# A change to a kernel

A Trainium2 kernel in raw Bass for eight cores. Each change is traced through the code before it is run; then its result is given, and at the end why.

## The inputs

From the reference program:

~~~python
D_MODEL = 1024
BATCH = 1
SEQ = 512
DEPTH = 1
CONV_WIDTH = D_MODEL
CONV_K = 3
N_HEADS = 8
HEAD_DIM = D_MODEL // (2 * N_HEADS)
V_DIM = 2 * HEAD_DIM
ATTN_QK = N_HEADS * 2 * HEAD_DIM
ATTN_V = N_HEADS * V_DIM
ROT_DIM = HEAD_DIM // 4
ROPE_THETA = 500000.0
Q_BLOCK = 128
N_KEYS = 128
N_EXPERTS = N_KEYS * N_KEYS
PK_HEADS = 8
PK_DIM = 256
PK_HALF = PK_DIM // 2
PK_TOPK = 16
PEER_CHUNK = 128
ALPHA = (2 * DEPTH) ** 0.25
BETA = (8 * DEPTH) ** -0.25
LN_EPS = 1e-5
IN_WIDTHS = (CONV_WIDTH, CONV_WIDTH, CONV_WIDTH, ATTN_QK, ATTN_QK, ATTN_V, 2 * D_MODEL)
kernel_name = "hybrid_conv_diffattn_peer_deepnorm"
_drawn_inputs = setup_inputs
def setup_inputs(seed: int = 0) -> dict:
    key = jax.random.key(seed)
    ks = jax.random.split(key, 24)
    f32 = jnp.float32
    D = D_MODEL
    sd = D ** -0.5
    nrm = lambda k, shape, s: jax.random.normal(k, shape, f32) * s
    x = jax.random.normal(ks[0], (BATCH, SEQ, D), f32)
    offs = jax.random.randint(ks[1], (BATCH, 1), 0, 4096, dtype=jnp.int32)
    positions = offs + jnp.arange(SEQ, dtype=jnp.int32)[None, :]
    w_in = jnp.concatenate([
        nrm(ks[2], (DEPTH, D, 3 * CONV_WIDTH + 2 * ATTN_QK), sd),
        nrm(ks[3], (DEPTH, D, ATTN_V), sd * BETA),
        nrm(ks[4], (DEPTH, D, 2 * D), sd)], axis=-1)
    return {
        "x": x,
        "positions": positions,
        "w_in": w_in,
        "conv_w": nrm(ks[5], (DEPTH, CONV_K, CONV_WIDTH), CONV_K ** -0.5),
        "conv_b": nrm(ks[6], (DEPTH, CONV_WIDTH), 0.02),
        "gate_b": nrm(ks[7], (DEPTH, 2 * D), 0.1),
        "lambda_q1": nrm(ks[8], (DEPTH, HEAD_DIM), 0.1),
        "lambda_k1": nrm(ks[9], (DEPTH, HEAD_DIM), 0.1),
        "lambda_q2": nrm(ks[10], (DEPTH, HEAD_DIM), 0.1),
        "lambda_k2": nrm(ks[11], (DEPTH, HEAD_DIM), 0.1),
        "subln_g": 1.0 + nrm(ks[12], (DEPTH, V_DIM), 0.02),
        "w_conv_out": nrm(ks[13], (DEPTH, CONV_WIDTH, D), CONV_WIDTH ** -0.5),
        "w_attn_out": nrm(ks[14], (DEPTH, ATTN_V, D), ATTN_V ** -0.5),
        "w_o": nrm(ks[15], (DEPTH, D, D), sd * BETA),
        "ln1_g": 1.0 + nrm(ks[16], (DEPTH, D), 0.02),
        "ln1_b": nrm(ks[17], (DEPTH, D), 0.02),
        "w_pq": nrm(ks[18], (DEPTH, D, PK_HEADS * PK_DIM), sd),
        "sub_keys": nrm(ks[19], (DEPTH, PK_HEADS, 2, N_KEYS, PK_HALF), PK_HALF ** -0.5),
        "u_tab": nrm(ks[20], (DEPTH, N_EXPERTS, D), sd),
        "v_tab": nrm(ks[21], (DEPTH, N_EXPERTS, D), BETA),
        "ln2_g": 1.0 + nrm(ks[22], (DEPTH, D), 0.02),
        "ln2_b": nrm(ks[23], (DEPTH, D), 0.02),
    }
def setup_inputs(seed=0):
    import zlib
    import numpy as np
    out = dict(_drawn_inputs(seed))
    spreads = {}
    factors = {'conv_b': 2.79,
     'lambda_k1': 4.868,
     'lambda_q2': 5.317,
     'subln_g': 3.32,
     'ln2_g': 2.826,
     'ln2_b': 2.909}
    for name, (base, spread) in spreads.items():
        noise = np.random.default_rng([zlib.crc32(name.encode()), seed]).standard_normal(out[name].shape)
        drawn = base * np.exp(spread * noise) if base else spread * noise
        out[name] = __import__('jax').numpy.asarray(drawn.astype(out[name].dtype))
    for name, factor in factors.items():
        out[name] = (out[name] * factor).astype(out[name].dtype)
    return out
~~~

## The kernel

This version passes the check below. Parts that the changes do not touch are left out, as marked.

~~~python
import math
from contextlib import ExitStack
import concourse.bass as bass
import numpy as np
from concourse import mybir
F32 = mybir.dt.float32
F32R = mybir.dt.float32r
I32 = mybir.dt.int32
U32 = mybir.dt.uint32
ACT = mybir.ActivationFunctionType
ALU = mybir.AluOpType
AX = mybir.AxisListType
CORES = 8
P = 128
D = 1024
T = 512
OWN = T // CORES
HALO = 2
TILE = 32
DT = D // P
TT = T // P
HALF = D // 2
HEADS = 8
PAIRS = HEADS // 2
HD = 64
CONV_K = 3
ALPHA = 2 ** 0.25
LAM_INIT = 0.8 - 0.6 * math.exp(0.0)
LN_EPS = 1e-5
SCALE = HD ** -0.5
ROT_DIM = HD // 4
HALF_ROT = ROT_DIM // 2
ROPE_THETA = 500000.0
NEG = -3.0e38
PK_HEADS = 8
FOLDS = PK_HEADS // 2
N_KEYS = 128
TOPK = 16
GROUP = 8
IN_FLIGHT = 8
SLOTS = 24
PAIR_SLOTS = SLOTS // 2
CONV_PARTS = [[f"{name}{c}" for c in range(2 * part, 2 * part + 2) for name in "hc"] for part in range(4)]
ORDER = (["k0"] + ["x"] * TT + ["k1", "k2", "k3"] + ["q"] * DT + ["k4", "k5"] + ["b"] * DT + ["k6", "k7"] + CONV_PARTS[0] + CONV_PARTS[1]
         + ["x_rows"] * TT + CONV_PARTS[2] + CONV_PARTS[3] + ["conv_gate"] * DT + ["attn_gate"] * DT + [f"v{h}" for h in range(HEADS)]
         + ["conv_out"] * DT + ["attn_out"] * DT + ["w_o"] * DT + ["pq01"] * DT + ["pq23"] * DT)
PANELS = len(ORDER)
FIRST = {name: ORDER.index(name) for name in ORDER}
KEY_SLOTS = 6
EARLY = 1 + TT + 1
WO_CHUNKS = (0, 1, 4, 5, 2, 3, 6, 7)
DONE = {name: PANELS - ORDER[::-1].index(name) for name in ORDER}
DONE["k0"] = DONE["x"]
BLOCKS = ["q", "k4", "k5", "b", "h", "c", "conv_gate", "attn_gate", "o",
          "conv_out", "attn_out0", "attn_out1", "w_o", "pq0", "pq1", "pq2", "pq3", "ln2_gain", "ln2_shift"]
TURNS = ["q", "probs0", "probs1", "halo_sums", "probs2", "probs3", "z", "halo", "b", "y", "merged0", "merged1", "moments1", "x1",
         "pq0", "pq1", "pq2", "pq3", "moments2"]
def row(ap, at):
    return ap[:, at:at + 1].rearrange("p a n -> p (a n)")
class Chain:
    def __init__(self, engine, sem):
        self.engine, self.sem, self.n = engine, sem, 0
    def do(self, instruction):
        self.n += 1
        instruction.then_inc(self.sem, 1)
        return self.n
    def after(self, n):
        self.engine.wait_ge(self.sem, n)
    def step(self, instruction):
        self.after(self.do(instruction))
class Banks:
    def __init__(self, ctx, nc, name, order):
        self.order = order
        self.banks = ctx.enter_context(nc.psum_tensor(name, [P, 2, 512], F32))
        self.read = [ctx.enter_context(nc.semaphore(f"{name}_read{b}")) for b in range(2)]
    def __getitem__(self, name):
        return self.banks[:, self.order.index(name) % 2]
    def reading(self, name):
        return self.read[self.order.index(name) % 2]
    def wait_free(self, pe, name):
        if self.order.index(name) >= 2:
            pe.wait_ge(self.reading(name), self.order.index(name) // 2)
        return self[name]
    def wait_read(self, engine, name):
        engine.wait_ge(self.reading(name), self.order.index(name) // 2 + 1)
def tiles(nc, ctx, *named, side="left"):
    return [ctx.enter_context(nc.sbuf_tensor(name, shape, dtype, side=side)) for name, shape, dtype in named]
def sems(nc, ctx, names):
    return [ctx.enter_context(nc.semaphore(n)) for n in names.split()]
class Ring:
    def __init__(self, nc, ctx, panels):
        self.nc, self.panels = nc, panels
        self.rows, = tiles(nc, ctx, ("ring", [P, SLOTS, D], F32))
        self.loaded = [ctx.enter_context(nc.semaphore(f"panels_loaded{s}")) for s in range(PAIR_SLOTS)]
        self.early = [ctx.enter_context(nc.semaphore(f"panel{n}_loaded")) for n in range(EARLY)]
        self.used = ctx.enter_context(nc.semaphore("panels_used"))
    def load(self, sp, pair):
        s = pair % PAIR_SLOTS
        if 2 * pair < EARLY:
            for n in range(2):
                sp.dma_start(self.rows[:, 2 * s + n], self.panels[pair][:, n]).then_inc(self.early[2 * pair + n], 16)
            return
        if pair >= PAIR_SLOTS:
            sp.wait_ge(self.used, 2 * (pair - PAIR_SLOTS) + 2)
        sp.dma_start(self.rows[:, 2 * s:2 * s + 2], self.panels[pair]).then_inc(self.loaded[s], 16)
    def panel(self, engine, n):
        if n < EARLY:
            engine.wait_ge(self.early[n], 16)
        else:
            slot, loads = n % SLOTS, n // SLOTS + 1
            engine.wait_ge(self.loaded[slot // 2], 16 * (loads - 1 if slot < EARLY else loads))
        return self.rows[:, n % SLOTS]
    def folded(self, pe, out, left, first, release=True, columns=slice(0, HALF), chunks=range(DT), begin=True):
        for c in chunks:
            panel = self.panel(pe, first + c)
            for half in range(2):
                last = self.nc.tensor.matmul(out[OWN * half:OWN * half + OWN], left(c),
                                             panel[:, HALF * half + columns.start:HALF * half + columns.stop],
                                             start=(begin and c == 0), stop=(c == DT - 1))
            if release:
                last.then_inc(self.used, 1)
        return last
class FoldedNorm:
    def __init__(self, nc, ctx, name, place):
        self.nc = nc
        self.gain, self.shift, self.stats, self.own, self.spread, self.root, self.eps = tiles(
            nc, place, (f"{name}_gain", [P, HALF], F32), (f"{name}_shift", [P, HALF], F32), (f"{name}_stats", [P, 2, 6], F32),
            (f"{name}_own", [P, 2], F32), (f"{name}_spread", [P, 2], F32), (f"{name}_root", [P, 2], F32),
            (f"{name}_eps", [P, 1], F32), side="right")
        self.loaded, self.repeated, self.kept, self.moments_ready, self.exchanged, self.var_ready, self.root_ready = sems(
            nc, ctx, f"{name}_loaded {name}_repeated {name}_kept {name}_moments_ready {name}_exchanged {name}_var_ready "
            f"{name}_root_ready")
    def load(self, queue, rows, gain, shift):
        for n, source in enumerate((gain, shift)):
            queue.dma_start(rows[2 * n:2 * n + 2], source.rearrange("o (h n) -> (o h) n", h=2)).then_inc(self.loaded, 16)
    def repeat(self, pe, rows, choose, banks):
        pe.wait_ge(self.loaded, 32)
        for n in range(2):
            self.nc.tensor.matmul(banks[n], choose[:, n], rows, start=True, stop=True).then_inc(self.repeated, 1)
    def keep(self, act, banks):
        for n, to in enumerate((self.gain, self.shift)):
            act.wait_ge(self.repeated, n + 1)
            self.nc.scalar.activation(to[:], banks[n], ACT.Copy).then_inc(self.kept, 1)
    def begin(self, chain):
        chain.step(self.nc.vector.memset(self.eps[:], LN_EPS))
    def moments(self, chain, z, written=()):
        for part in range(2):
            if written:
                chain.after(written[part])
            seen = chain.do(self.nc.vector.bn_stats(self.stats[:, part],
                                                    z[:, HALF // 2 * part:HALF // 2 * part + HALF // 2]))
        chain.after(seen)
        self.nc.vector.bn_aggr(self.own[:], self.stats[:].rearrange("p a n -> p (a n)")).then_inc(self.moments_ready, 1)
    def exchange(self, pe, average, out):
        pe.wait_ge(self.moments_ready, 1)
        self.nc.tensor.matmul(out, average[:], self.own[:], start=True, stop=True).then_inc(self.exchanged, 1)
    def take_root(self, act):
        act.wait_ge(self.var_ready, 1)
        self.nc.scalar.activation(self.root[:, 0:1], self.spread[:, 1:2], ACT.Sqrt, bias=self.eps[:]) \
            .then_inc(self.root_ready, 1)
    def normalize(self, dve, chain, z, averages, read, done, parts=1):
        v_, spread, mean, variance = self.nc.vector, self.spread, averages[:, 0:1], averages[:, 1:2]
        dve.wait_ge(self.kept, 2)
        dve.wait_ge(self.exchanged, 1)
        chain.step(v_.tensor_tensor(spread[:, 0:1], self.own[:, 0:1], mean, ALU.subtract))
        v_.scalar_tensor_tensor(spread[:, 1:2], spread[:, 0:1], spread[:, 0:1], variance, ALU.mult, ALU.add) \
            .then_inc(self.var_ready, 1)
        v_.scalar_tensor_tensor(z, z, mean, self.gain[:], ALU.subtract, ALU.mult).then_inc(read[0], 1)
        dve.wait_ge(*read)
        dve.wait_ge(self.root_ready, 1)
        chain.step(v_.reciprocal(self.root[:, 1:2], self.root[:, 0:1]))
        for part in range(parts):
            at = slice(HALF // parts * part, HALF // parts * part + HALF // parts)
            v_.scalar_tensor_tensor(z[:, at], z[:, at], self.root[:, 1:2], self.shift[:, at], ALU.mult, ALU.add) \
                .then_inc(done, 1)
class Shared:
    def __init__(self, nc, ctx, a):
        self.ring = Ring(nc, ctx, a["panels"])
        self.identity, self.average, self.choose, self.x1 = tiles(
            nc, ctx, ("identity", [P, P], F32), ("average", [P, P], F32), ("choose", [4, 2, P], F32), ("x1", [P, HALF], F32))
        self.proj = Banks(ctx, nc, "proj", BLOCKS)
        self.turn = Banks(ctx, nc, "turn", TURNS)
        self.scores = ctx.enter_context(nc.psum_tensor("scores", [P, 4, 512], F32))
        self.turned, self.x1_ready, self.ax_done = sems(nc, ctx, "turned x1_ready ax_done")
    def turn_rows(self, nc, pe, name, rows, count=4):
        out = self.turn.wait_free(pe, name)
        for j in range(count):
            last = nc.tensor.transpose(out[:, P * j:P * j + P], rows(j), self.identity[:])
        last.then_inc(self.turned, 1)
    def wait_turned(self, engine, name):
        groups = [x for x in TURNS if x != "halo_sums" and not x.startswith("moments")]
        engine.wait_ge(self.turned, groups.index(name) + 1)
        return self.turn[name]
class Mixers:
    MAGIC = 1.5 * 2.0 ** 23
    FULL = 2 * math.pi
    FULL_1, FULL_2 = 6.28125, float(np.float32(FULL - 6.28125))
    FULL_3 = FULL - FULL_1 - FULL_2
    HALF_TURN = float(np.nextafter(np.float32(math.pi), np.float32(0)))
    ANGLES = T + HALF_ROT
    def __init__(self, nc, ctx, a, shared):
        self.nc, self.a, self.shared = nc, a, shared
        (self.own, self.halo, self.halo_tile, self.h_rows, self.z_rows, self.b_rows, self.zT, self.halo_rows, self.conv_w,
         self.conv_b, self.o_stat, self.lam, self.freq, self.freq_row, self.own_position) = tiles(
            nc, ctx, ("own", [P, DT, OWN], F32), ("halo", [P, DT, HALO], F32), ("halo_tile", [P, DT, TILE], F32),
            ("h_rows", [P, HALF], F32), ("z_rows", [P, HALF], F32), ("b_rows", [P, HALF], F32), ("zT", [P, DT, HALO + OWN], F32),
            ("halo_rows", [P, HALF], F32), ("conv_w", [P, CONV_K, DT], F32),
            ("conv_b", [P, DT], F32), ("o_stat", [P, 3, PAIRS], F32), ("lam", [P, 8], F32), ("freq", [P, 2], F32),
            ("freq_row", [P, HALF_ROT], F32), ("own_position", [P, 2], F32))
        self.ones, self.gate_rows = tiles(nc, ctx, ("ones", [1, P], F32), ("gate_rows", [4, HALF], F32))
        with ExitStack() as first:
            self.x_hi, self.x_lo, self.wk_hi, self.wk_lo = tiles(
                nc, first, ("x_hi", [P, DT, T], F32R), ("x_lo", [P, DT, T], F32R), ("wk_hi", [P, 2, D], F32R),
                ("wk_lo", [P, 2, D], F32R))
        with ExitStack() as second:
            self.rows_hi, self.rows_lo, self.aT_hi, self.aT_lo = tiles(
                nc, second, ("rows_hi", [P, TT, D], F32R), ("rows_lo", [P, TT, D], F32R),
                ("aT_hi", [P, TT, HEADS * OWN], F32R), ("aT_lo", [P, TT, HEADS * OWN], F32R))
        with ExitStack() as first:
            (self.mask, self.trig, self.kT, self.k_partner, self.q_rows, self.q_rot, self.qT, self.scores_in, self.a_rows,
             self.stat) = tiles(
                nc, first, ("mask", [P, T], F32), ("trig", [P, 2, self.ANGLES], F32), ("kT", [P, KEY_SLOTS, T], F32),
                ("k_partner", [P, T], F32), ("q_rows", [P, 2 * PAIRS, HD], F32),
                ("q_rot", [P, 4, 2 * PAIRS, HALF_ROT], F32), ("qT", [P, 2, PAIRS, P], F32),
                ("scores_in", [P, 2, 2, T], F32), ("a_rows", [P, 2, T], F32), ("stat", [P, 2, 10], F32), side="right")
        with ExitStack() as second:
            (self.axT, self.conv, self.conv_T, self.gate, self.o_rows, self.subln, self.yT, self.mergedT) = tiles(
                nc, second, ("axT", [P, DT, T], F32), ("conv", [P, DT, OWN], F32), ("conv_T", [P, DT, OWN], F32), ("gate", [P, 2, HALF], F32),
                ("o_rows", [P, PAIRS, P], F32),
                ("subln", [P, P], F32), ("yT", [P, PAIRS, P], F32), ("mergedT", [P, 4, P], F32), side="right")
            self.norm = FoldedNorm(nc, ctx, "ln1", second)
        self.norm_rows = self.z_rows[0:4]
        self.branch, self.squares = self.h_rows, self.conv[:].rearrange("p a n -> p (a n)").rearrange("p (a n) -> p a n", n=P)
        self.lam_row = self.a_rows[0:1, 0, 0:4 * HD]
        self.position, self.position_row = self.kT[0:1, 0].bitcast(I32), self.k_partner[0:1]
        self.angle, self.part = (self.scores_in[:, n].rearrange("p a n -> p (a n)")[:, 0:self.ANGLES] for n in range(2))
        (self.tables_loaded, self.position_loaded, self.position_cast, self.rows_spread, self.lam_loaded, self.own_loaded, self.identity_loaded, self.mask_loaded, self.conv_loaded, self.gate_rows_loaded,
         self.subln_loaded, self.x1_loaded, self.wk_hi_taken, self.wk_lo_taken, self.x_hi_taken, self.x_lo_taken, self.early_read,
         self.rows_hi_taken, self.rows_lo_taken, self.tables_ready, self.sin_ready, self.lam_ready, self.lam_exp,
         self.k_ready, self.q_ready, self.qT_clear, self.scored, self.scores_read, self.bias_ready, self.exp_done,
         self.diff_ready, self.aT_hi_ready, self.halo_clear, self.halo_tiled, self.halo_summed, self.c_moved, self.halo_ready, self.z_ready, self.conv_ready, self.axT_ready,
         self.o_sums, self.o_root, self.y_ready, self.attn_out_done, self.merged_ready, self.steps) = sems(
            nc, ctx, "tables_loaded position_loaded position_cast rows_spread lam_loaded own_loaded identity_loaded mask_loaded conv_loaded gate_rows_loaded "
            "subln_loaded x1_loaded wk_hi_taken wk_lo_taken x_hi_taken x_lo_taken early_read "
            "rows_hi_taken rows_lo_taken tables_ready sin_ready lam_ready lam_exp "
            "k_ready q_ready qT_clear scored scores_read bias_ready exp_done "
            "diff_ready aT_hi_ready halo_clear halo_tiled halo_summed c_moved halo_ready z_ready conv_ready axT_ready "
            "o_sums o_root y_ready attn_out_done merged_ready mixer_steps")
    def sync(self, sp, load_keys):
        a, ring = self.a, self.shared.ring
        def own_columns():
            sp.dma_start(self.own[:], a["own_columns"]).then_inc(self.own_loaded, 16)
        def softmax_own():
            sp.dma_start(self.shared.identity[:], a["identity"]).then_inc(self.identity_loaded, 16)
            sp.dma_start(self.mask[:], a["mask"]).then_inc(self.mask_loaded, 16)
        def conv_own():
            sp.dma_start(self.halo[:], a["halo_columns"]).then_inc(self.conv_loaded, 16)
            sp.dma_start(self.conv_w[:], a["conv_w_columns"]).then_inc(self.conv_loaded, 16)
            sp.dma_start(self.conv_b[:], a["conv_b_columns"]).then_inc(self.conv_loaded, 16)
        def residual():
            sp.dma_start(self.shared.average[:], a["average"]).then_inc(self.x1_loaded, 16)
            sp.dma_start(self.shared.x1[:], a["own_rows"]).then_inc(self.x1_loaded, 16)
            self.shared.wait_turned(sp, "z")
            self.norm.load(sp, self.norm_rows, a["ln1_g"], a["ln1_b"])
        others = {FIRST["q"] // 2: own_columns, FIRST["b"] // 2: softmax_own,
                  FIRST["h0"] // 2: conv_own, FIRST["attn_out"] // 2: residual, FIRST["w_o"] // 2: lambda: load_keys(sp)}
        for pair in range(PANELS // 2):
            if pair in others:
                others[pair]()
            ring.load(sp, pair)
    def key_bank(self, head):
        return self.shared.proj[f"k{head}"] if head in (4, 5) else self.shared.scores[:, head % 6]
# ... lines 273 to 289 left out
    def tensor(self, pe):
        nc, shared = self.nc, self.shared
        ring, proj, turn, scores = shared.ring, shared.proj, shared.turn, shared.scores
        def spread_rows():
            pe.wait_ge(self.position_cast, 1)
            nc.tensor.matmul(turn["probs0"], self.ones[:], self.position_row, start=True, stop=True).then_inc(self.rows_spread, 1)
            pe.wait_ge(self.lam_loaded, 64)
            nc.tensor.matmul(turn["q"][:, 0:4 * HD], self.ones[:], self.lam_row, start=True, stop=True) \
                .then_inc(self.rows_spread, 1)
        def turn_queries():
            pe.wait_ge(self.q_ready, 1)
            pe.wait_ge(self.lam_ready, 1)
            pe.wait_ge(self.identity_loaded, 16)
            shared.turn_rows(nc, pe, "q", lambda j: self.q_rows[:, 2 * j:2 * j + 2].rearrange("p a n -> p (a n)"))
# ... lines 304 to 328 left out
        def own_block(name, left, biased=False):
            ring.folded(pe, proj[name] if biased else proj.wait_free(pe, name), left, FIRST[name], begin=not biased)
        def bias(branch, name):
            pe.wait_ge(self.gate_rows_loaded, 32)
            nc.tensor.matmul(proj.wait_free(pe, name), shared.choose[:, branch], self.gate_rows[:], start=True, stop=False)
        def keep_clock(out, operand, count):
            for _ in range(count):
                nc.tensor.matmul(out[:, 0:2 * P], operand[:, 0:P], operand, start=True, stop=True)
# ... lines 337 to 359 left out
        def score(pair):
            shared.turn.wait_read(pe, "q")
            pe.wait_ge(self.k_ready, 8 if pair >= 2 else 2 * pair + 2)
            if pair >= 2:
                pe.wait_ge(self.scores_read, 2 * pair - 2)
            for component in range(2):
                for parity in range(2):
                    head = 2 * pair + parity
                    half, j = head // PAIRS, head % PAIRS
                    last = nc.tensor.matmul(
                        scores[OWN * parity:OWN * parity + OWN, 2 * (pair % 2) + component],
                        self.qT[:, component, j, OWN * half:OWN * half + OWN], self.kT[:, head % KEY_SLOTS], start=True, stop=True)
            last.then_inc(self.scored, 1)
        def turn_probs(pair):
            pe.wait_ge(self.diff_ready, pair + 1)
            shared.turn_rows(nc, pe, f"probs{pair}", lambda j: self.a_rows[:, pair % 2, P * j:P * j + P])
        def own_tokens(c):
            return self.own[:, c]
# ... lines 378 to 440 left out
        ring.folded(pe, out, lambda c: self.conv_T[:, c], FIRST["conv_out"], chunks=range(6, DT))
        def attn_out(part, chunks):
            return ring.folded(pe, proj[f"attn_out{part}"][:, 0:2 * P],
                               lambda c: self.yT[:, c // 2, OWN * (c % 2):OWN * (c % 2) + OWN], FIRST["attn_out"],
                               release=(part == 1), columns=slice(2 * P * part, 2 * P * part + 2 * P), chunks=chunks)
        def turn_merged(part):
            pe.wait_ge(self.merged_ready, part + 1)
            shared.turn_rows(nc, pe, f"merged{part}", lambda j: self.branch[:, P * (2 * part + j):P * (2 * part + j) + P],
                             count=2)
        def w_o(chunks):
            ring.folded(pe, proj["w_o"], lambda n: self.mergedT[:, WO_CHUNKS[n] % 4, OWN * (WO_CHUNKS[n] // 4):
                                                                OWN * (WO_CHUNKS[n] // 4) + OWN],
                        FIRST["w_o"], chunks=chunks)
# ... lines 454 to 458 left out
        turn_merged(0)
        attn_out(1, range(5, DT))
        shared.turn.wait_read(pe, "merged0")
        proj.wait_free(pe, "w_o")
        w_o(range(2))
        turn_merged(1)
        w_o(range(2, 4))
        shared.turn.wait_read(pe, "merged1")
        w_o(range(4, DT))
        pe.wait_ge(self.x1_loaded, 32)
        merged = self.mergedT[:, 0:2].rearrange("p a n -> p (a n)")
        self.norm.repeat(pe, self.norm_rows, shared.choose, [scores[:, 2], scores[:, 3]])
        keep_clock(scores[:, 0], merged, 1)
        self.norm.exchange(pe, shared.average, shared.turn.wait_free(pe, "moments1")[:, 0:2])
        keep_clock(scores[:, 0], merged, 5)
    def scalar(self, act):
        nc, shared = self.nc, self.shared
        ring, proj, turn = shared.ring, shared.proj, shared.turn
        def wk_high(head):
            panel = ring.panel(act, FIRST[f"k{head}"])
            if head >= 2:
                act.wait_ge(ring.used, DONE[f"k{head - 2}"])
            nc.scalar.activation(self.wk_hi[:, head % 2], panel, ACT.Copy).then_inc(self.wk_hi_taken, 1)
        def product_out(name, to, done, function=ACT.Copy):
            act.wait_ge(*done)
            nc.scalar.activation(to, proj[name], function).then_inc(proj.reading(name), 1)
        def turned_out(name, to):
            bank = shared.wait_turned(act, name)
            nc.scalar.activation(to, bank.rearrange("p (j n) -> p j n", j=4), ACT.Copy).then_inc(turn.reading(name), 1)
        def exponentials(pair):
            s = pair % 2
            act.wait_ge(self.bias_ready, pair + 1)
            for component in range(2):
                nc.scalar.activation(self.scores_in[:, s, component], self.scores_in[:, s, component], ACT.Exp,
                                     bias=self.stat[:, s, 2 + component:3 + component], scale=SCALE,
                                     accum_out=self.stat[:, s, 4 + component:5 + component]).then_inc(self.exp_done, 1)
        def probs_high(pair):
            bank = shared.wait_turned(act, f"probs{pair}")
            nc.scalar.activation(self.aT_hi[:, :, P * pair:P * pair + P], bank.rearrange("p (j n) -> p j n", j=TT),
                                 ACT.Copy).then_inc(self.aT_hi_ready, 1)
        def rows_high(n):
            panel = ring.panel(act, FIRST["x_rows"] + n)
            nc.scalar.activation(self.rows_hi[:, n], panel, ACT.Copy).then_inc(self.rows_hi_taken, 1)
        act.dma_start(self.position, self.a["positions"]).then_inc(self.position_loaded, 16)
        for n, name in enumerate(("lambda_q1", "lambda_k1", "lambda_q2", "lambda_k2")):
            act.dma_start(self.lam_row[:, HD * n:HD * n + HD], self.a[name]).then_inc(self.lam_loaded, 16)
        wk_high(0)
        for n in range(TT):
            nc.scalar.activation(self.x_hi[:, 2 * n:2 * n + 2].rearrange("p a n -> p (a n)"),
                                 ring.panel(act, FIRST["x"] + n), ACT.Copy).then_inc(self.x_hi_taken, 1)
        for head in range(1, 4):
            wk_high(head)
# ... lines 511 to 516 left out
        product_out("q", self.q_rows[:].rearrange("p a n -> p (a n)"), (ring.used, DONE["q"]))
        bank = shared.wait_turned(act, "q")
        act.wait_ge(self.qT_clear, 1)
        for component in range(2):
            rows = slice(HD * component, HD * component + HD)
            last = nc.scalar.activation(self.qT[rows, component], bank[rows].rearrange("p (j n) -> p j n", j=PAIRS),
                                        ACT.Copy)
        last.then_inc(turn.reading("q"), 1)
        wk_high(6)
        act.wait_ge(self.lam_ready, 1)
# ... lines 527 to 538 left out
        product_out("h", self.h_rows[:], (ring.used, DONE["c7"]))
        nc.scalar.activation(self.halo_rows[0:2 * TILE], turn["halo_sums"][2 * TILE:4 * TILE], ACT.Copy).then_inc(self.c_moved, 1)
        probs_high(2)
        probs_high(3)
        act.dma_start(self.subln[:], self.a["subln_g"].broadcast_to([P, P])).then_inc(self.subln_loaded, 16)
        product_out("conv_gate", self.gate[:, 0], (ring.used, DONE["conv_gate"]), ACT.Sigmoid)
        bank = shared.wait_turned(act, "z")
        nc.scalar.activation(self.zT[:, :, HALO:], bank.rearrange("p (c n) -> p c n", c=DT), ACT.Copy) \
            .then_inc(turn.reading("z"), 1)
        product_out("attn_gate", self.gate[:, 1], (ring.used, DONE["attn_gate"]), ACT.Sigmoid)
        for c in range(DT):
            act.wait_ge(shared.ax_done, c + 1)
            nc.scalar.activation(self.axT[:, c], shared.scores[:, c % 4], ACT.Copy).then_inc(self.axT_ready, 1)
            if c == 4:
                bank = shared.wait_turned(act, "halo").rearrange("p (j t n) -> p j t n", j=4, t=P // TILE)
                nc.scalar.activation(self.zT[:, :, 0:HALO].rearrange("p (j a) n -> p j a n", a=2), bank[:, :, 0:2, 0:HALO],
                                     ACT.Copy).then_inc(turn.reading("halo"), 1)
        product_out("o", self.o_rows[:].rearrange("p a n -> p (a n)"), (ring.used, DONE["v7"]))
        act.wait_ge(self.o_sums, 1)
# ... lines 558 to 560 left out
        for part in range(2):
            bank = shared.wait_turned(act, f"merged{part}")[:, 0:2 * P]
            nc.scalar.activation(self.mergedT[:, 2 * part:2 * part + 2], bank.rearrange("p (j n) -> p j n", j=2),
                                 ACT.Copy).then_inc(turn.reading(f"merged{part}"), 1)
        self.norm.keep(act, [shared.scores[:, 2], shared.scores[:, 3]])
        self.norm.take_root(act)
    def vector(self, dve):
        nc, shared = self.nc, self.shared
        ring, proj, turn, x1 = shared.ring, shared.proj, shared.turn, shared.x1
# ... lines 570 to 572 left out
        trig, part, angle, lam = self.trig, self.part, self.angle, self.lam
        def reduced(function, quarter):
            to = trig[:, function]
            step(v_.tensor_scalar(part, angle, 1 / self.FULL, quarter, ALU.mult, ALU.add))
            step(v_.tensor_scalar(part, part, self.MAGIC, None, ALU.add))
            step(v_.tensor_scalar(part, part, -self.MAGIC, None, ALU.add))
            step(v_.scalar_tensor_tensor(to, part, -self.FULL_1, angle, ALU.mult, ALU.add))
            step(v_.scalar_tensor_tensor(to, part, -self.FULL_2, to, ALU.mult, ALU.add))
            step(v_.scalar_tensor_tensor(to, part, -self.FULL_3, to, ALU.mult, ALU.add))
            if quarter:
                step(v_.tensor_scalar(to, to, quarter * self.FULL, None, ALU.add))
            return v_.tensor_scalar(to, to, self.HALF_TURN, -self.HALF_TURN, ALU.min, ALU.max)
# ... lines 585 to 622 left out
        def rotate_queries():
            proj.wait_read(dve, "q")
            first, second = self.q_rows[:, :, 0:HALF_ROT], self.q_rows[:, :, HALF_ROT:ROT_DIM]
            cos, sin = (trig[:, n, None, T:].broadcast_to([P, 2 * PAIRS, HALF_ROT]) for n in range(2))
            for n, (rows, by) in enumerate(((first, cos), (second, sin), (second, cos), (first, sin))):
                last = chain.do(v_.tensor_tensor(self.q_rot[:, n], rows, by, ALU.mult))
            chain.after(last)
            v_.tensor_tensor(first, self.q_rot[:, 0], self.q_rot[:, 1], ALU.subtract)
            v_.tensor_tensor(second, self.q_rot[:, 2], self.q_rot[:, 3], ALU.add).then_inc(self.q_ready, 1)
# ... lines 632 to 653 left out
        def probs_low(pair):
            dve.wait_ge(self.aT_hi_ready, pair + 1)
            at = (slice(None), slice(None), slice(P * pair, P * pair + P))
            v_.tensor_tensor(self.aT_lo[at], turn[f"probs{pair}"].rearrange("p (j n) -> p j n", j=TT),
                             self.aT_hi[at].bitcast(F32), ALU.subtract).then_inc(turn.reading(f"probs{pair}"), 1)
        dve.wait_ge(self.sin_ready, 1)
        for head in range(2):
# ... lines 661 to 696 left out
        dve.wait_ge(ring.used, DONE["c7"])
        v_.tensor_tensor(self.z_rows[:], proj["c"], self.h_rows[:], ALU.mult).then_inc(proj.reading("c"), 1)
        proj.wait_read(dve, "c")
        dve.sem_inc(self.z_ready, 1)
        dve.wait_ge(self.c_moved, 1)
        moved = self.halo_rows[0:2 * TILE]
        v_.tensor_tensor(moved, turn["halo_sums"][0:2 * TILE], moved, ALU.mult).then_inc(turn.reading("halo_sums"), 1)
        turn.wait_read(dve, "halo_sums")
        dve.sem_inc(self.halo_ready, 1)
# ... lines 706 to 708 left out
        turn.wait_read(dve, "z")
        def over_tokens(columns):
            return columns[:, :, None].broadcast_to([P, DT, OWN])
        conv, conv_T, zT = self.conv, self.conv_T, self.zT
# ... lines 713 to 715 left out
        for n in (1, 0):
            step(v_.tensor_tensor(conv[:], zT[:, :, n:n + OWN], over_tokens(self.conv_w[:, n]), ALU.mult))
            step(v_.tensor_tensor(conv_T[:], conv_T[:], conv[:], ALU.add))
        bank = shared.wait_turned(dve, "b").rearrange("p (j a n) -> p j a n", j=4, a=2)
        for half in range(2):
            chunk = conv_T[:, 4 * half:4 * half + 4]
            last = v_.tensor_tensor(chunk, chunk, bank[:, :, half], ALU.mult)
        last.then_inc(turn.reading("b"), 1)
        turn.wait_read(dve, "b")
        dve.sem_inc(self.conv_ready, 1)
# ... lines 726 to 739 left out
        gated = self.gate[:, 0]
        v_.tensor_tensor(gated, proj["conv_out"], gated, ALU.mult).then_inc(proj.reading("conv_out"), 1)
        proj.wait_read(dve, "conv_out")
        for part in range(2):
            name, at = f"attn_out{part}", slice(2 * P * part, 2 * P * part + 2 * P)
            dve.wait_ge(*((ring.used, DONE["attn_out"]) if part else (self.attn_out_done, 1)))
            v_.tensor_tensor(self.branch[:, at], proj[name][:, 0:2 * P], self.gate[:, 1, at], ALU.mult) \
                .then_inc(proj.reading(name), 1)
            proj.wait_read(dve, name)
            v_.tensor_tensor(self.branch[:, at], self.branch[:, at], gated[:, at], ALU.add).then_inc(self.merged_ready, 1)
        dve.wait_ge(self.x1_loaded, 32)
        dve.wait_ge(ring.used, DONE["w_o"])
        v_.scalar_tensor_tensor(x1[:], x1[:], ALPHA, proj["w_o"], ALU.mult, ALU.add).then_inc(proj.reading("w_o"), 1)
        proj.wait_read(dve, "w_o")
        self.norm.moments(chain, x1[:])
        self.norm.normalize(dve, chain, x1[:], turn["moments1"][:, 0:2],
                            (turn.reading("moments1"), TURNS.index("moments1") // 2 + 1), shared.x1_ready)
class Peer:
    def __init__(self, nc, ctx, a, shared, out):
        self.nc, self.a, self.shared, self.out = nc, a, shared, out
        (self.keys, self.stack, self.count16, self.x1T, self.x1_both, self.q_rows, self.qT, self.s, self.s_rest, self.best,
         self.best_at, self.best_at_f, self.first_pair, self.pair, self.pair_rest, self.top, self.top_at, self.key_at, self.number,
         self.one_hot, self.picks, self.expert, self.below, self.shares, self.share_sums, self.dots, self.weight,
         self.diagonal) = tiles(
            nc, ctx, ("sub_keys", [P, 2 * PK_HEADS, N_KEYS], F32), ("stack", [P, OWN], F32), ("count16", [P, TOPK], F32),
            ("x1T", [P, DT, 2, OWN], F32), ("x1_both", [P, D], F32), ("pq_rows", [P, 2, 2 * P], F32),
            ("pqT", [P, 2, 2, P], F32), ("s", [P, FOLDS, 2, N_KEYS], F32), ("s_rest", [P, 2, N_KEYS], F32),
            ("best", [P, 2, TOPK], F32), ("best_at", [P, 2, TOPK], U32), ("best_at_f", [P, 2, TOPK], F32),
            ("first_pair", [P, GROUP * GROUP], F32), ("pair", [P, TOPK * TOPK], F32), ("pair_rest", [P, TOPK * TOPK], F32), ("top", [P, FOLDS, TOPK], F32),
            ("top_at", [P, 2, GROUP], U32), ("key_at", [P, 2, GROUP], U32), ("number", [P, 2, GROUP], F32),
            ("one_hot", [P, 2, GROUP, TOPK], F32), ("picks", [P, 2, GROUP], F32), ("expert", [P, FOLDS, TOPK], U32),
            ("below", [P, FOLDS, TOPK], F32), ("shares", [P, FOLDS, TOPK], F32), ("share_sums", [P, 2, FOLDS], F32),
            ("dots", [P, FOLDS, TOPK], F32), ("weight", [P, FOLDS, TOPK], F32), ("diagonal", [P, 2, TOPK, OWN], F32))
        self.norm = FoldedNorm(nc, ctx, "ln2", ctx)
        self.norm_rows, = tiles(nc, ctx, ("norm_rows", [4, HALF], F32), side="right")
        self.gathered = [ctx.enter_context(nc.semaphore(f"gathered{n}")) for n in range(SLOTS)]
        (self.keys_loaded, self.stack_loaded, self.pq_done, self.x1T_half, self.x1T_copied, self.x1_copied, self.x1_both_ready, self.q_scored,
         self.s_ready, self.picked, self.top_ready, self.shares_done, self.dotted, self.gelu_done, self.weight_ready,
         self.added, self.first_summed, self.normed, self.stored, self.steps) = sems(
            nc, ctx, "keys_loaded stack_loaded pq_done x1T_half x1T_copied x1_copied x1_both_ready q_scored "
            "s_ready picked top_ready shares_done dotted gelu_done weight_ready added first_summed normed stored peer_steps")
        self.order = [(fold, table, k) for fold in range(FOLDS) for table in range(2) for k in range(TOPK)]
        self.sums = [shared.scores[:, part, 0:HALF // 2] for part in range(2)]
    def row(self, engine, fold, table, k):
        n = self.order.index((fold, table, k))
        engine.wait_ge(self.gathered[n % SLOTS], 16 * (n // SLOTS) + 16)
        return self.shared.ring.rows[:, self.slot(n)]
    def slot(self, n):
        return (PANELS + n) % SLOTS
    def scored(self, fold):
        return self.shared.scores[:, 2 + fold % 2, 0:2 * N_KEYS].rearrange("p (j n) -> p j n", j=2)
    def load_keys(self, sp):
        a = self.a
        sp.wait_ge(self.shared.ax_done, DT)
        sp.dma_start(self.keys[:], a["sub_keys_columns"]).then_inc(self.keys_loaded, 16)
        sp.dma_start(self.count16[:], a["count16"].broadcast_to([P, TOPK])).then_inc(self.stack_loaded, 16)
        sp.dma_start(self.stack[:], a["stack"]).then_inc(self.stack_loaded, 16)
    def sync(self, sp):
        a, shared = self.a, self.shared
        sp.wait_ge(shared.x1_ready, 1)
        self.norm.load(sp, self.norm_rows, a["ln2_g"], a["ln2_b"])
        self.store(sp, 0)
        sp.wait_ge(self.stored, 32)
    def store(self, queue, part):
        at = slice(HALF // 2 * part, HALF // 2 * part + HALF // 2)
        queue.wait_ge(self.normed, part + 1)
        queue.dma_start(self.out[:, at], self.shared.x1[:, at]).then_inc(self.stored, 16)
    def pool(self, pool):
        for n, (fold, table, k) in enumerate(self.order):
            if n < SLOTS:
                last_panel = PANELS - SLOTS + n
                if last_panel < FIRST["pq01"]:
                    pool.wait_ge(self.shared.ring.used, last_panel + 1)
                else:
                    pool.wait_ge(self.pq_done, 2 if last_panel < FIRST["pq23"] else 4)
            else:
                before_fold, before_table, before_k = self.order[n - SLOTS]
# ... lines 817 to 823 left out
                self.shared.ring.rows[:, self.slot(n)], None, self.a[("u_tab", "v_tab")[table]][0],
                bass.IndirectOffsetOnAxis(ap=self.expert[:, fold, k:k + 1], axis=0)).then_inc(self.gathered[n % SLOTS], 16)
    def tensor(self, pe):
        nc, shared = self.nc, self.shared
        ring, proj, turn, scores = shared.ring, shared.proj, shared.turn, shared.scores
        def queries(fold):
            at = 2 * P * (fold % 2)
            out = proj.wait_free(pe, f"pq{fold}")[:, 0:2 * P]
            for half in range(2):
                if fold == 0:
                    pe.wait_ge(*((turn.reading("x1"), TURNS.index("x1") // 2 + 1) if half else (self.x1T_half, 1)))
                last = ring.folded(pe, out, lambda c: self.x1T[:, c, 0], FIRST[("pq01", "pq23")[fold // 2]], release=False,
                                   columns=slice(at, at + 2 * P), chunks=range(DT // 2 * half, DT // 2 * half + DT // 2))
            last.then_inc(self.pq_done, 1)
        def score(fold):
            proj.wait_read(pe, f"pq{fold}")
            shared.turn_rows(nc, pe, f"pq{fold}", lambda j: self.q_rows[:, fold % 2, P * j:P * j + P], count=2)
            shared.turn.wait_read(pe, f"pq{fold}")
            if fold == 2:
                pe.wait_ge(self.picked, TOPK // GROUP)
            elif fold == 3:
                pe.wait_ge(self.s_ready, 1)
            for key in range(2):
                for side in range(2):
                    last = nc.tensor.matmul(
                        scores[OWN * side:OWN * side + OWN, 2 + fold % 2, N_KEYS * key:N_KEYS * key + N_KEYS],
                        self.qT[:, fold % 2, key, OWN * side:OWN * side + OWN], self.keys[:, 2 * (2 * fold + key) + side],
                        start=True, stop=True)
            last.then_inc(self.q_scored, 1)
        pe.wait_ge(shared.x1_ready, 1)
        shared.turn_rows(nc, pe, "x1", lambda j: shared.x1[:, P * j:P * j + P])
        queries(0)
        pe.wait_ge(self.keys_loaded, 16)
        score(0)
        pe.wait_ge(self.x1T_copied, 1)
        for c in range(DT):
            last = nc.tensor.transpose(scores[:, c // 4, P * (c % 4):P * (c % 4) + P],
                                       self.x1T[:, c].rearrange("p a n -> p (a n)"), shared.identity[:])
        last.then_inc(self.x1_copied, 1)
        queries(1)
        queries(2)
        score(1)
        queries(3)
        score(2)
        score(3)
        self.norm.repeat(pe, self.norm_rows[:], shared.choose, [proj.wait_free(pe, name) for name in ("ln2_gain", "ln2_shift")])
        pe.wait_ge(self.x1_both_ready, 2)
        for fold in range(FOLDS):
            pe.wait_ge(self.weight_ready, fold + 1)
# ... lines 873 to 875 left out
                    for half in range(2):
                        first = HALF * half + HALF // 2 * part
                        last = nc.tensor.matmul(self.sums[part][OWN * half:OWN * half + OWN], self.diagonal[:, fold % 2, k],
                                                rows[:, first:first + HALF // 2], start=(fold == 0 and k == 0),
                                                stop=(fold == FOLDS - 1 and k == TOPK - 1))
                    if part == 0 and fold == FOLDS - 1 and k == TOPK - 1:
                        last.then_inc(self.first_summed, 1)
                last.then_inc(self.added, 1)
        self.norm.exchange(pe, shared.average, shared.turn.wait_free(pe, "moments2")[:, 0:2])
    def scalar(self, act):
        nc, shared = self.nc, self.shared
        proj, turn = shared.proj, shared.turn
        bank = shared.wait_turned(act, "x1").rearrange("p (j a n) -> p j a n", j=4, a=2)
        nc.scalar.activation(self.x1T[:, 0:4, 0], bank[:, :, 0], ACT.Copy).then_inc(self.x1T_half, 1)
        nc.scalar.activation(self.x1T[:, 4:8, 0], bank[:, :, 1], ACT.Copy).then_inc(turn.reading("x1"), 1)
        for fold in range(FOLDS):
            name = f"pq{fold}"
            act.wait_ge(self.pq_done, fold + 1)
            if fold >= 2:
                shared.wait_turned(act, f"pq{fold - 2}")
            nc.scalar.activation(self.q_rows[:, fold % 2], proj[name][:, 0:2 * P], ACT.Copy).then_inc(proj.reading(name), 1)
            bank = shared.wait_turned(act, name)
            if fold >= 2:
                act.wait_ge(self.q_scored, fold - 1)
            nc.scalar.activation(self.qT[:, fold % 2], bank[:, 0:2 * P].rearrange("p (j n) -> p j n", j=2), ACT.Copy) \
                .then_inc(turn.reading(name), 1)
            if fold:
                act.wait_ge(self.q_scored, fold + 1)
                nc.scalar.activation(self.s[:, fold], self.scored(fold), ACT.Copy).then_inc(self.s_ready, 1)
            if fold == 0:
                act.wait_ge(self.x1_copied, 1)
                for n in range(2):
                    nc.scalar.activation(self.x1_both[:, HALF * n:HALF * n + HALF], shared.scores[:, n], ACT.Copy) \
                        .then_inc(self.x1_both_ready, 1)
        self.norm.keep(act, [proj[name] for name in ("ln2_gain", "ln2_shift")])
        def share(fold):
            act.wait_ge(self.top_ready, fold + 1)
            nc.scalar.activation(self.shares[:, fold], self.below[:, fold], ACT.Exp,
                                 accum_out=self.share_sums[:, 0, fold:fold + 1]).then_inc(self.shares_done, 1)
        share(0)
        for fold in range(FOLDS):
            if fold + 1 < FOLDS:
                share(fold + 1)
            act.wait_ge(self.dotted, TOPK * (fold + 1))
            nc.scalar.activation(self.weight[:, fold], self.dots[:, fold], ACT.Gelu).then_inc(self.gelu_done, 1)
        self.norm.take_root(act)
        self.store(act, 1)
    def vector(self, dve):
        nc, shared = self.nc, self.shared
        v_ = nc.vector
        chain = Chain(dve, self.steps)
        step, do, after = chain.step, chain.do, chain.after
        x1 = shared.x1
        shared.turn.wait_read(dve, "x1")
        v_.tensor_copy(self.x1T[:, :, 1], self.x1T[:, :, 0]).then_inc(self.x1T_copied, 1)
        self.norm.begin(chain)
        dve.wait_ge(self.stack_loaded, 32)
        s, rest, best, at, at_f = self.s, self.s_rest, self.best, self.best_at, self.best_at_f
        def pick(fold, group):
# ... lines 935 to 972 left out
        def pick_fold(fold):
            dve.wait_ge(*((self.s_ready, fold) if fold else (self.q_scored, 1)))
            for group in range(TOPK // GROUP):
                pick(fold, group)
            v_.tensor_tensor(self.below[:, fold], self.top[:, fold], self.top[:, fold, 0:1].broadcast_to([P, TOPK]),
                             ALU.subtract).then_inc(self.top_ready, 1)
# ... lines 979 to 1002 left out
        for part in range(2):
# ... lines 1004 to 1011 left out
        shared = Shared(nc, whole, a)
# ... lines 1013 to 1016 left out
        def _(sp):
            mixers.sync(sp, peer.load_keys)
            peer.sync(sp)
        @block.gpsimd
        def _(pool):
            mixers.pool(pool)
            peer.pool(pool)
        @block.tensor
        def _(pe):
            mixers.tensor(pe)
            peer.tensor(pe)
        @block.scalar
        def _(act):
            mixers.scalar(act)
            peer.scalar(act)
        @block.vector
        def _(dve):
            mixers.vector(dve)
            peer.vector(dve)
def folded(rows):
    return np.ascontiguousarray(rows.reshape(OWN, 2, HALF).transpose(1, 0, 2).reshape(P, HALF))
def columns(v):
    v = v.reshape(*v.shape[:-1], -1, P)
    return np.ascontiguousarray(np.moveaxis(v, -1, 0))
def laid_out(i):
    at = {name: D * n for n, name in enumerate(("h", "b", "c", "q", "k", "v", "conv_gate", "attn_gate"))}
# ... lines 1043 to 1047 left out
    def head_panel(first, head):
        w = w_in[:, first + P * head:first + P * head + P]
        return w.reshape(DT, P, P).transpose(1, 0, 2).reshape(P, D)
# ... lines 1051 to 1074 left out
    shared = {n: i[n] for n in kept} | {
# ... lines 1076 to 1082 left out
        "average": np.tile(np.eye(OWN, dtype=np.float32) / 2, (2, 2)),
        "stack": np.tile(np.eye(OWN, dtype=np.float32), (2, 1)),
# ... lines 1085 to 1088 left out
    before = np.concatenate([np.zeros((HALO, D), x.dtype), x])
    own = []
    for core in range(CORES):
# ... lines 1092 to 1095 left out
        own.append({
# ... lines 1097 to 1099 left out
            "own_position": np.tile(i["positions"][0, first:first + OWN], 2)[:, None],
            "mask": np.tile(np.where(seen, 0.0, NEG).astype(np.float32), (2, 1)),
        })
    return shared, own
def kernel(**inputs):
# ... lines 1105 to 1107 left out
    shared, own = laid_out({n: np.asarray(v) for n, v in inputs.items()})
    a = {n: nc.dram_tensor(f"in_{n}", v.shape, mybir.dt.from_np(v.dtype), kind="ExternalInput").ap()
         for n, v in (shared | own[0]).items()}
    out = nc.dram_tensor("out", (P, HALF), F32, kind="ExternalOutput").ap()
# ... lines 1112 to 1118 left out
~~~

## The check

Each version is built for the chip and then run in the instruction-level simulator with its race detector on. The run must end, and the outputs must be finite and agree with the reference within bounds. A version can fail by a data race, a semaphore race, a deadlock, NaN or inf, wrong values, a read of memory that it has not written, or a refusal by the build. The simulator fills memory that was never written with NaN and refuses most reads of bytes that still belong to an earlier tile.

## Change 1, to the kernel above

~~~diff
--- before.py
+++ after.py
@@ -49,6 +49,7 @@
 KEY_SLOTS = 6
 EARLY = 1 + TT + 1
 WO_CHUNKS = (0, 1, 4, 5, 2, 3, 6, 7)
+X1_HALVES = (WO_CHUNKS[:DT // 2], WO_CHUNKS[DT // 2:])
 DONE = {name: PANELS - ORDER[::-1].index(name) for name in ORDER}
 DONE["k0"] = DONE["x"]
 BLOCKS = ["q", "k4", "k5", "b", "h", "c", "conv_gate", "attn_gate", "o",
@@ -468,9 +469,8 @@
         pe.wait_ge(self.x1_loaded, 32)
         merged = self.mergedT[:, 0:2].rearrange("p a n -> p (a n)")
         self.norm.repeat(pe, self.norm_rows, shared.choose, [scores[:, 2], scores[:, 3]])
-        keep_clock(scores[:, 0], merged, 1)
         self.norm.exchange(pe, shared.average, shared.turn.wait_free(pe, "moments1")[:, 0:2])
-        keep_clock(scores[:, 0], merged, 5)
+        keep_clock(scores[:, 0], merged, 2)
     def scalar(self, act):
         nc, shared = self.nc, self.shared
         ring, proj, turn = shared.ring, shared.proj, shared.turn
@@ -753,7 +753,7 @@
         proj.wait_read(dve, "w_o")
         self.norm.moments(chain, x1[:])
         self.norm.normalize(dve, chain, x1[:], turn["moments1"][:, 0:2],
-                            (turn.reading("moments1"), TURNS.index("moments1") // 2 + 1), shared.x1_ready)
+                            (turn.reading("moments1"), TURNS.index("moments1") // 2 + 1), shared.x1_ready, parts=2)
 class Peer:
     def __init__(self, nc, ctx, a, shared, out):
         self.nc, self.a, self.shared, self.out = nc, a, shared, out
@@ -773,10 +773,10 @@
         self.norm = FoldedNorm(nc, ctx, "ln2", ctx)
         self.norm_rows, = tiles(nc, ctx, ("norm_rows", [4, HALF], F32), side="right")
         self.gathered = [ctx.enter_context(nc.semaphore(f"gathered{n}")) for n in range(SLOTS)]
-        (self.keys_loaded, self.stack_loaded, self.pq_done, self.x1T_half, self.x1T_copied, self.x1_copied, self.x1_both_ready, self.q_scored,
+        (self.keys_loaded, self.stack_loaded, self.pq_done, self.x1_half_turned, self.x1T_half, self.x1T_copied, self.x1_copied, self.x1_both_ready, self.q_scored,
          self.s_ready, self.picked, self.top_ready, self.shares_done, self.dotted, self.gelu_done, self.weight_ready,
          self.added, self.first_summed, self.normed, self.stored, self.steps) = sems(
-            nc, ctx, "keys_loaded stack_loaded pq_done x1T_half x1T_copied x1_copied x1_both_ready q_scored "
+            nc, ctx, "keys_loaded stack_loaded pq_done x1_half_turned x1T_half x1T_copied x1_copied x1_both_ready q_scored "
             "s_ready picked top_ready shares_done dotted gelu_done weight_ready added first_summed normed stored peer_steps")
         self.order = [(fold, table, k) for fold in range(FOLDS) for table in range(2) for k in range(TOPK)]
         self.sums = [shared.scores[:, part, 0:HALF // 2] for part in range(2)]
@@ -796,7 +796,7 @@
         sp.dma_start(self.stack[:], a["stack"]).then_inc(self.stack_loaded, 16)
     def sync(self, sp):
         a, shared = self.a, self.shared
-        sp.wait_ge(shared.x1_ready, 1)
+        sp.wait_ge(shared.x1_ready, 2)
         self.norm.load(sp, self.norm_rows, a["ln2_g"], a["ln2_b"])
         self.store(sp, 0)
         sp.wait_ge(self.stored, 32)
@@ -833,7 +833,7 @@
                 if fold == 0:
                     pe.wait_ge(*((turn.reading("x1"), TURNS.index("x1") // 2 + 1) if half else (self.x1T_half, 1)))
                 last = ring.folded(pe, out, lambda c: self.x1T[:, c, 0], FIRST[("pq01", "pq23")[fold // 2]], release=False,
-                                   columns=slice(at, at + 2 * P), chunks=range(DT // 2 * half, DT // 2 * half + DT // 2))
+                                   columns=slice(at, at + 2 * P), chunks=X1_HALVES[half])
             last.then_inc(self.pq_done, 1)
         def score(fold):
             proj.wait_read(pe, f"pq{fold}")
@@ -850,8 +850,12 @@
                         self.qT[:, fold % 2, key, OWN * side:OWN * side + OWN], self.keys[:, 2 * (2 * fold + key) + side],
                         start=True, stop=True)
             last.then_inc(self.q_scored, 1)
-        pe.wait_ge(shared.x1_ready, 1)
-        shared.turn_rows(nc, pe, "x1", lambda j: shared.x1[:, P * j:P * j + P])
+        out = shared.turn.wait_free(pe, "x1")
+        for part, turned in enumerate((self.x1_half_turned, shared.turned)):
+            pe.wait_ge(shared.x1_ready, part + 1)
+            for j in range(2 * part, 2 * part + 2):
+                last = nc.tensor.transpose(out[:, P * j:P * j + P], shared.x1[:, P * j:P * j + P], shared.identity[:])
+            last.then_inc(turned, 1)
         queries(0)
         pe.wait_ge(self.keys_loaded, 16)
         score(0)
@@ -885,9 +889,12 @@
     def scalar(self, act):
         nc, shared = self.nc, self.shared
         proj, turn = shared.proj, shared.turn
-        bank = shared.wait_turned(act, "x1").rearrange("p (j a n) -> p j a n", j=4, a=2)
-        nc.scalar.activation(self.x1T[:, 0:4, 0], bank[:, :, 0], ACT.Copy).then_inc(self.x1T_half, 1)
-        nc.scalar.activation(self.x1T[:, 4:8, 0], bank[:, :, 1], ACT.Copy).then_inc(turn.reading("x1"), 1)
+        bank = turn["x1"].rearrange("p (j a n) -> p a j n", j=4, a=2)
+        x1T = self.x1T[:].rearrange("p (a j) c n -> p a j c n", a=2)
+        act.wait_ge(self.x1_half_turned, 1)
+        nc.scalar.activation(x1T[:, :, 0:2, 0], bank[:, :, 0:2], ACT.Copy).then_inc(self.x1T_half, 1)
+        shared.wait_turned(act, "x1")
+        nc.scalar.activation(x1T[:, :, 2:4, 0], bank[:, :, 2:4], ACT.Copy).then_inc(turn.reading("x1"), 1)
         for fold in range(FOLDS):
             name = f"pq{fold}"
             act.wait_ge(self.pq_done, fold + 1)
~~~

### Trace

1. Hunks in order.
   - Constants: `X1_HALVES` = `WO_CHUNKS` cut in two, (0,1,4,5) and (2,3,6,7).
   - Mixers.tensor: one `keep_clock(scores[:, 0], merged, 1)` goes, and the trailing count falls from 5 to 2. Touches `scores` bank 0.
   - Mixers.vector: `normalize(..., parts=2)`. Touches `x1` halves of 256 columns and the increments of `x1_ready`.
   - Peer.__init__: a new semaphore `x1_half_turned`, in both the tuple and the name string.
   - Peer.sync: `x1_ready` wait goes from 1 to 2.
   - queries: `chunks=X1_HALVES[half]`.
   - Peer.tensor: the x1 transposes are written as two parts of two, incrementing `x1_half_turned` and then `shared.turned`. Touches the `turn` bank of "x1".
   - Peer.scalar: two copies out of that bank, the first after `x1_half_turned`. Touches `x1T`.

2. Constants and semaphore names. `DT // 2` is 4, so the halves hold chunks 0,1,4,5 and 2,3,6,7: eight different chunks. In the tuple and the string, `x1_half_turned` stands between `pq_done` and `x1T_half`, so no neighbouring name shifts.

3. keep_clock. Do the removed matmuls take any wait with them? `keep_clock` holds only matmuls onto `out[:, 0:2 * P]`. `exchange` brings its own `pe.wait_ge(self.moments_ready, 1)`. The remaining two write `scores` bank 0, while ACT's `norm.keep` reads `scores[:, 2]` and `scores[:, 3]`, which are other banks. The next printed writer of bank 0 is PE again, with the `x1_copied` transposes. Nothing depends on the count.

4. normalize with two parts. Part 0 has `at` = 0:256 and part 1 has 256:512. Each reads and writes `z[:, at]` and reads `self.shift[:, at]`, then `.then_inc(done, 1)`. So `x1_ready` reaches 1 after columns 0:256 and 2 after 256:512. The preceding first multiply over all of `z` is closed by `dve.wait_ge(*read)`, and the reciprocal by `chain.step`. The two part writes are disjoint, so no read-after-write on DVE needs a wait between them.

5. Who waits on `x1_ready`? Printed waits are SP's, now 2, and PE's, `part + 1`, so 1 then 2. SP's ln2 row load thus still follows the whole normalization. Some lines of vector, pool and weigh_fold are left out; nothing is taken from them. PE's first transposes read `x1[:, 0:128]` and `x1[:, 128:256]` after value 1, while DVE may still write columns 256:512. Those are different SBUF bytes, so this part closes.

6. Semaphore counts for the turned groups. Formerly `turn_rows` gave `turned` one increment for "x1". Now part 0 increments `x1_half_turned` and part 1 increments `turned`, again one. `wait_turned(act, "x1")` and the later "pq0" groups keep their values. PE completes its transposes in issue order, so `turned` on j=3 covers all four. No cycle appears: PE part 1 waits only on DVE, and DVE's part 1 waits on nothing that ACT does after part 0.

7. Layout of the copies. Old: `x1T[:, 0:4, 0]` took `a=0` and chunks 4:8 took `a=1`, so chunk = 4a + j. New: `x1T[:].rearrange("p (a j) c n -> p a j c n", a=2)` with `[:, :, 0:2, 0]` has shape [128, 2, 2, 64] and covers chunks 0,1,4,5. The source `bank[:, :, 0:2]` in order p a j n has shape [128, 2, 2, 64], with a step 64 and j step 128. These read columns 0:256, exactly what j=0 and j=1 wrote. The second copy takes 2,3,6,7 from columns 256:512. Dim 0 stays the partition, and ACT may read PSUM and write SBUF.

8. queries(0). Half 0 waits `x1T_half` ≥ 1 and runs c = 0,1,4,5. Half 1 waits the reading of "x1" at 13 // 2 + 1 = 7 and runs 2,3,6,7. `start=(begin and c == 0)` fires on the first issued chunk, and `stop=(c == DT - 1)` on the last. The panel index is `first + c` with the same c as `left(c)`, and with `release=False` no `used` count depends on the order. `pq_done` follows c = 7. For folds 1 to 3 the same order applies; every sum still covers eight chunks.

9. The bank of "x1". In `TURNS`, "x1" has index 13, so it is `banks[:, 1]`, one 2 KiB bank of 512 fp32. `wait_free` asks `reading` ≥ 6 on that bank, which merged1 (index 11, wait_read value 6) supplies. The bank is therefore clear of older readers before the first transpose.

10. Can PE write that bank while ACT reads it? PE: j=0 and j=1 into columns 0:256, increment `x1_half_turned`; then `pe.wait_ge(shared.x1_ready, 2)`; then j=2 into 256:384 and j=3 into 384:512. ACT: `act.wait_ge(self.x1_half_turned, 1)`, then the activation reading `bank[:, :, 0:2]` and incrementing `x1T_half`. The question is whether any edge runs from `x1T_half` to the transposes of j=2,3, or from those transposes to the first ACT read.
   - PE's only wait before j=2 is on `x1_ready`, which DVE increments right after its second part. DVE's second part waits on nothing from ACT's x1T copy. PE looks at `x1T_half` only later, inside `queries(0)`.
   - ACT's first copy waits only on `x1_half_turned`; the wait on `turned` comes after it.
   So the read and the two writes are unordered. The columns are disjoint, but all 128 partitions of bank 1 are used by both. The Trainium skill's PSUM page states that a TensorE write and a ScalarE read on the same bank and quadrant at once raise a collision, disjoint columns included, and that guarding goes by bank and quadrant, not by address.

11. Is the overlap also likely in time? DVE's second part is about 256 elements at one per cycle, started right after the first, and at the end of it PE is released. Meanwhile PE turns two 128-column blocks and ACT begins its copy of 256 elements. By the skill's timing for ACT, a copy takes its fixed cost plus 0.833 ns per element, so about 400 ns. The two windows lie close together. Under the old code the conflict could not arise, since ACT's first copy came after `wait_turned(act, "x1")`, hence after all four transposes.

12. Remaining places. DVE's `x1T[:, :, 1]` copy waits `turn.wait_read(dve, "x1")`, value 7, so it follows both ACT copies: the second ACT copy carries that increment and ACT is strict FIFO. DVE's reads of "moments1" are in bank 0, not the bank of "x1". `queries(0)` writes a `proj` bank, not this one.

13. Weighing. Values, counts, shapes and waits otherwise agree, and no deadlock or unwritten read was found. The fault met first is the unordered PE write against ACT read in `turn` bank 1 at the x1 handover. It holds on any schedule as a missing order, and the windows lie near each other. The forecast is a PSUM bank conflict reported as a data race; the doubt left is whether the detector judges it by bank or by columns.

Verdict before the run: it fails with a data race (chance of passing: 10 in 100).

### Result

The version failed with a data race.

~~~text
PsumBankConflict: PSUM bank conflict (core 0): Activation READ(turn) and the earlier PE WRITE(turn) both use PSUM bank 3, partitions 0-31, and nothing orders them: the earlier instruction is PE instruction #814 and engine Activation is only synchronized with PE instructions through #812.
Prior Instruction I-2099 :  PE Matmult out=[dt.float32@turn_set+896:[[1024, 128], [1, 128]]] in=[dt.float32@identity_set:[[128, 128], [1, 128]], dt.float32@x1_set+384:[[512, 128], [1, 128]]] start_tensor_calc=True stop_tensor_calc=True is_transpose=True tile_size=(128, 128) tile_position=(0, 0)  update:S[turned]++1
Current Instruction I-2708 : ACT Activation wait:S[x1_half_turned]>=1 out=[dt.float32@x1T_set:[[1024, 128], [512, 2], [128, 2], [1, 64]]] in=[dt.float32@turn_set+512:[[1024, 128], [64, 2], [128, 2], [1, 64]], 0, 1, 0] func=ActivationFunctionType.Copy  update:S[x1T_half]++1
~~~

## Trying a fix

Step 10 found it: PE #814 is the j=3 transpose (`turn_set+896`), `x1_half_turned` covers only #812, and ACT's I-2708 reads bank 3 from `turn_set+512`. The repair supplies the missing edge: PE waits on `x1T_half` before j=2, keeping the split and needing no other bank.

~~~diff
--- before.py
+++ after.py
@@ -854,4 +854,6 @@
         for part, turned in enumerate((self.x1_half_turned, shared.turned)):
             pe.wait_ge(shared.x1_ready, part + 1)
+            if part:
+                pe.wait_ge(self.x1T_half, 1)
             for j in range(2 * part, 2 * part + 2):
                 last = nc.tensor.transpose(out[:, P * j:P * j + P], shared.x1[:, P * j:P * j + P], shared.identity[:])
~~~

The first ACT copy finishes before j=2 and j=3 write the bank, and the second copy still waits on `turned`, so both directions are ordered. The copy depends only on `x1_half_turned`, which PE increments before the new wait, so no cycle arises. `x1T_half` gains one count, as before. What remains is a fault hidden behind the first, perhaps in a left-out line that uses `x1_ready`; the traced counts make that unlikely. Chance of passing: 92 in 100.

The patched version passed the check.

The run confirms that the wait on `x1T_half` removes the report and that no other fault shows in this check; the patched version was not run on a chip. The patch cures the fault. It gives up the overlap of transposes j=2 and j=3 with ACT's first copy; another PSUM bank for one half could keep it. "Depends only on `x1_half_turned`" leaves out ACT's queue: `take_root` waits there for `var_ready`, which DVE raises before part 0.

## Why change 1 failed

The rule that decides the case is on the Trainium skill's PSUM page: a TensorE write and a ScalarE read on one bank and quadrant must be ordered, disjoint columns included. Before the change, ACT's first copy came after `wait_turned(act, "x1")`, hence after all four transposes. On a chip an overlap raises `PSUM_COLLISION` and can return wrong data; whether the two meet in time there is not run.

The trace in hindsight. The trace reached the real cause. Step 10 decided it: it looked for an edge both ways between ACT's first copy and j=2, j=3, and applied the bank and quadrant rule despite disjoint columns. Steps 6 and 9 also hold: PE part 1 and ACT's first copy form no cycle in the changed version, and `wait_free` needs 6, which merged1's index 11 supplies. The patched version adds one wait, on an increment whose copy needs only part 0 of PE's transposes, and it ends. The doubt left in step 13, whether the detector goes by bank or by columns, is settled: by bank and partitions. Step 11's closeness in time is an estimate, not run; the missing order does not rest on it.

To carry over. When one hand-over of a PSUM bank is split into halves with a semaphore each, check that no access of one engine to that bank, read or write, can run while another engine is still reading or writing the other half: disjoint columns do not separate two engines, only another bank, another quadrant or a wait does.
